# A change to a kernel

A Trainium2 kernel in raw Bass. Each change is traced through the code before it is run; then its result is given, and at the end why.

## The inputs

From the reference program:

~~~python
D_MODEL = 2048
BATCH = 1
SEQ = 256
DEPTH = 2
MEM_LEN = 256
HEAD_DIM = 128
RET_HEADS = 4
RET_WIDTH = RET_HEADS * HEAD_DIM
RET_CHUNK = 128
MLA_HEADS = 4
MLA_NOPE = 128
MLA_ROPE = 64
MLA_V = 128
MLA_Q_RANK = 384
MLA_KV_RANK = 128
MLA_WIDTH = MLA_HEADS * MLA_V
ATTN_BLOCK = 128
MLSTM_HEADS = 4
MLSTM_WIDTH = MLSTM_HEADS * HEAD_DIM
MLSTM_CHUNK = 128
CONV_WIDTH = 4
MEM_HEADS = 4
MEM_WIDTH = MEM_HEADS * HEAD_DIM
MIX_WIDTH = RET_WIDTH + MLA_WIDTH + MLSTM_WIDTH + MEM_WIDTH
ROPE_THETA = 10000.0
LN_EPS = 1e-5
RMS_EPS = 1e-6
DEEPNORM_ALPHA = (2 * DEPTH) ** 0.25
DEEPNORM_BETA = (8 * DEPTH) ** -0.25
IN_SPLITS = (RET_WIDTH, RET_WIDTH, RET_WIDTH,
             MLA_Q_RANK, MLA_KV_RANK, MLA_ROPE,
             MLSTM_WIDTH, MLSTM_WIDTH, MLSTM_WIDTH,
             MLSTM_HEADS, MLSTM_HEADS,
             MEM_WIDTH,
             MIX_WIDTH)
IN_WIDTH = sum(IN_SPLITS)
kernel_name = "hymba_ret_mla_mlstm_deepnorm"
_drawn_inputs = setup_inputs
def setup_inputs(seed: int = 0) -> dict:
    key = jax.random.key(seed)
    ks = jax.random.split(key, 24)
    f32 = jnp.float32
    def nrm(k, shape, std):
        return jax.random.normal(k, shape, f32) * std
    def gain(k, shape):
        return 1.0 + 0.02 * jax.random.normal(k, shape, f32)
    L = DEPTH
    return {
        "x": nrm(ks[0], (BATCH, SEQ, D_MODEL), 1.0),
        "mem": nrm(ks[1], (BATCH, MEM_LEN, D_MODEL), 1.0),
        "positions": jnp.tile(jnp.arange(SEQ, dtype=jnp.int32)[None, :], (BATCH, 1)),
        "w_in": nrm(ks[2], (L, D_MODEL, IN_WIDTH), D_MODEL ** -0.5),
        "ret_norm_g": gain(ks[3], (L, RET_WIDTH)),
        "mla_q_norm_g": gain(ks[4], (L, MLA_Q_RANK)),
        "mla_w_uq": nrm(ks[5], (L, MLA_Q_RANK, MLA_HEADS * (MLA_NOPE + MLA_ROPE)), MLA_Q_RANK ** -0.5),
        "mla_kv_norm_g": gain(ks[6], (L, MLA_KV_RANK)),
        "mla_w_ukv": nrm(ks[7], (L, MLA_KV_RANK, MLA_HEADS * (MLA_NOPE + MLA_V)), MLA_KV_RANK ** -0.5),
        "ml_conv_w": nrm(ks[8], (L, CONV_WIDTH, MLSTM_WIDTH), CONV_WIDTH ** -0.5),
        "ml_conv_b": nrm(ks[9], (L, MLSTM_WIDTH), 0.02),
        "ml_w_q": nrm(ks[10], (L, MLSTM_HEADS, HEAD_DIM, HEAD_DIM), HEAD_DIM ** -0.5),
        "ml_w_k": nrm(ks[11], (L, MLSTM_HEADS, HEAD_DIM, HEAD_DIM), HEAD_DIM ** -0.5),
        "ml_i_bias": nrm(ks[12], (L, MLSTM_HEADS), 0.1),
        "ml_f_bias": jnp.linspace(3.0, 6.0, MLSTM_HEADS, dtype=f32)[None, :] + nrm(ks[13], (L, MLSTM_HEADS), 0.1),
        "ml_skip": gain(ks[14], (L, MLSTM_WIDTH)),
        "ml_norm_g": gain(ks[15], (L, MLSTM_WIDTH)),
        "w_mem_kv": nrm(ks[16], (L, D_MODEL, 2 * MEM_WIDTH), D_MODEL ** -0.5),
        "w_out": nrm(ks[17], (L, MIX_WIDTH, D_MODEL), DEEPNORM_BETA * MIX_WIDTH ** -0.5),
        "ln_g": gain(ks[18], (L, D_MODEL)),
        "ln_b": nrm(ks[19], (L, D_MODEL), 0.02),
    }
def setup_inputs(seed=0):
    import zlib
    import numpy as np
    out = dict(_drawn_inputs(seed))
    spreads = {}
    factors = {'mem': 3.695,
     'ret_norm_g': 8.0,
     'mla_q_norm_g': 8.0,
     'mla_kv_norm_g': 8.0,
     'ml_conv_b': 8.0,
     'ml_i_bias': 64.0,
     'ml_skip': 23.343,
     'ml_norm_g': 8.0,
     'w_mem_kv': 3.553}
    for name, (base, spread) in spreads.items():
        noise = np.random.default_rng([zlib.crc32(name.encode()), seed]).standard_normal(out[name].shape)
        drawn = base * np.exp(spread * noise) if base else spread * noise
        out[name] = __import__('jax').numpy.asarray(drawn.astype(out[name].dtype))
    for name, factor in factors.items():
        out[name] = (out[name] * factor).astype(out[name].dtype)
    return out
~~~

## The kernel

This version passes the check below. Parts that the changes do not touch are left out, as marked.

~~~python
from contextlib import ExitStack
import numpy as np
import concourse.bass as bass
from concourse import mybir
F32 = mybir.dt.float32
F32R = mybir.dt.float32r
I32 = mybir.dt.int32
ALU = mybir.AluOpType
ACT = mybir.ActivationFunctionType
AX = mybir.AxisListType
P = 128
DEPTH = 2
# ... lines 13 to 15 left out
HEADS = 4
HD = 128
NOPE, ROT = 128, 64
QRANK, KVRANK = 384, 128
TAPS = 4
NT = SEQ // P
KT = D_MODEL // P
# ... lines 23 to 42 left out
CHUNKS = [("memv", W, "tok"), *_halves("memk", "lx", "cq"),
# ... lines 44 to 47 left out
NCH = len(CHUNKS)
# ... lines 49 to 53 left out
SPAN = [KT // 2 if layout == "feat" else KT for _, _, layout in CHUNKS]
WIDTH = [2 * w if layout == "feat" else w for _, w, layout in CHUNKS]
SLOT_AT = np.concatenate([[0], np.cumsum(SPAN)]).tolist()
PLACE = [(c, k) for c in range(NCH) for k in range(SPAN[c])]
SLOTS = len(PLACE)
PAIRS = SLOTS // 2
RAW = 4
RING = 5
# ... lines 62 to 70 left out
FR, FM = HD // 2, ROT // 2
# ... lines 72 to 74 left out
def _put(table, slot, *step):
    table.setdefault(slot, []).append(step)
for _j in range(8):
    _put(LATER_PE, 16 + 2 * _j, "xT", _j)
for _h in range(HEADS):
    _put(PE_AT, 69 + 6 * _h, "mem_scores", _h)
    _put(PE_AT, (78, 84, 91, 98)[_h], "mem_pT", _h)
    _put(PE_AT, 153 + 6 * _h, "mla_scores", _h)
# ... lines 83 to 89 stand in the diff
        (119, "ml_out", 0), (121, "ml_out", 1), (127, "ml_out", 2), (129, "ml_out", 3),
        (131, "mla_qr", 0), (132, "mla_qr", 1), (133, "mla_kn", 0), (135, "mla_kn", 1),
        (136, "mla_qn", 0), (138, "mla_qn", 1), (140, "mla_v", 0), (142, "mla_v", 1), (143, "qrT", 0),
        (150, "cellT", 0), (151, "cellT", 1),
        (154, "rqT", 0), (155, "rqT", 1), (170, "rkT", 0), (172, "rkT", 1),
# ... lines 95 to 112 left out
for _s, *_step in [
        (28, "part", "memk", 0), (36, "part", "memk", 1), (44, "part", "lx", 0), (52, "part", "lx", 1),
        (60, "part", "cq", 0), (68, "part", "cq", 1),
        (188, "part", "z3_", 0), (196, "part", "z3_", 1), (204, "part", "z2_", 0), (212, "part", "z2_", 1),
# ... lines 117 to 123 stand in the diff
        (138, "mla_kn", 0), (140, "mla_kn", 1), (141, "mla_qn", 0), (143, "mla_qn", 1),
        (145, "mla_v", 0), (147, "mla_v", 1), (149, "qrT", 0),
        (160, "rqT", 0), (161, "rqT", 1), (176, "rkT", 0), (178, "rkT", 1),
# ... lines 127 to 142 left out
for _h in range(HEADS):
    _put(DVE_AT, 74 + 6 * _h, "mem_max", _h)
    _put(DVE_AT, 76 + 6 * _h, "mem_norm", _h)
    _put(DVE_AT, 85 + 6 * _h + _h // 2, "lo", "mem_pT", _h)
    _put(DVE_AT, 158 + 6 * _h, "mla_max", _h)
    _put(DVE_AT, 160 + 6 * _h, "mla_norm", _h)
for _s, *_step in [
# ... lines 150 to 153 left out
        (221, "joined", "z1_", 0), (229, "joined", "z1_", 1), (237, "joined", "z0_", 0), (245, "joined", "z0_", 1),
        (99, "mem_out", 0), (110, "mem_out", 1),
# ... lines 156 to 165 stand in the diff
        (137, "q_rope", 0), (138, "q_rope", 1),
        (156, "cellT", 0), (157, "cellT", 1),
# ... lines 168 to 193 left out
LAST = NCH - 1
# ... lines 195 to 201 left out
def two_pi_parts():
    first = 6.28125
# ... lines 204 to 206 left out
class Signal:
    def __init__(self, sem, per_layer, before=0, step=1):
        self.sem, self.per_layer, self.before, self.step = sem, per_layer, before, step
    def at(self, layer, i):
        return layer * (self.per_layer * self.step) + (self.before + i + 1) * self.step
def build_trunk(nc, a, out):
    ctx = ExitStack()
    with ctx:
        def sb(name, shape, dt=F32):
            return ctx.enter_context(nc.sbuf_tensor(name, shape, dt))
        def signal(name, per_layer, before=0, step=1):
            return Signal(ctx.enter_context(nc.semaphore(name)), per_layer, before, step)
# ... lines 219 to 228 left out
        raw = sb("raw", [P, RAW, 2 * 512])
        hi, lo = sb("hi", [P, RING, 512], F32R), sb("lo", [P, RING, 512], F32R)
# ... lines 231 to 233 left out
        B, Br = [], []
# ... lines 235 to 264 left out
        memT = [B[i][:, 0:4 * SEQ] for i in range(4)]
        turn1 = B[4][:, 0:NT * (FR + FM)].rearrange("p (i f) -> p i f", i=NT)
        whole = B[4][:, 512:512 + 2 * NT * (FR + FM)].rearrange("p (a i f) -> p a i f", a=2, i=NT)
        angle = B[5][:, 0:2 * NT * (FR + FM)].rearrange("p (a i f) -> p a i f", a=2, i=NT)
        heads = lambda buf: buf[:, 0:1024].rearrange("p (h t) -> p h t", h=HEADS)
        tokens = lambda buf: buf[:, 0:1024].rearrange("p (i w) -> p i w", i=NT)
        mKT, cQT = (heads(Br[0]), heads(Br[8])), (heads(Br[2]), heads(Br[5]))
        mV = (tokens(Br[1]), tokens(Br[9]))
# ... lines 273 to 280 stand in the diff
        lw = B[6][:, 0:1024].rearrange("p (q h e) -> p q h e", q=2, h=HEADS)
        row = [B[6][0:HEADS, r * SEQ:(r + 1) * SEQ] for r in range(4)]
        sigo = rv = B[6][:, 0:1024].rearrange("p (i w) -> p i w", i=NT)
        cqn = B[7][:, 0:NT * 512].rearrange("p (i w) -> p i w", i=NT)
        knT = B[7][:, 0:1024].rearrange("p (h t) -> p h t", h=HEADS)
        cT = B[8][:, 0:1024].rearrange("p (j t) -> p j t", j=4)
        mrow = B[9][:, 0:1024].rearrange("p (h t) -> p h t", h=HEADS)
        qnT = mlao = B[9][:, 0:1024].rearrange("p (h t) -> p h t", h=HEADS)
# ... lines 289 to 306 left out
        tri, big = const[:, K_TRI:K_TRI + TRI], const[:, K_BIG:K_BIG + TRI]
# ... lines 308 to 313 stand in the diff
        acc_read = [signal(f"acc_read{p}", 0, before=2) for p in range(2)]
# ... lines 315 to 317 left out
        job_done = signal("job_done", 0)
        bank_read = [signal(f"bank_read{b}", 0, before=1) for b in range(NBANK)]
        memb_in = [signal(f"mem_in{q}", 0, step=16) for q in range(len(MEM_PIECES))]
        rotary_in, ident_in, const_in = (signal(n, 0, step=16) for n in ("rotary_in", "ident_in", "const_in"))
        x_in = [signal(f"x_in{cb}", 0, step=16) for cb in range(4)]
        raw_head = signal("raw_head", 0, step=16)
        xT_in = [signal(f"xT_in{q}", 0, step=16) for q in range(4)]
# ... lines 325 to 328 left out
        lw_in = signal("lw_in", 1, step=16)
# ... lines 330 to 336 left out
        conv_done, xc_done = signal("conv_done", 1), signal("xc_done", 2)
# ... lines 338 to 364 left out
        def place(l, t, ring):
            if stays(l, t):
                return (ml if ring is hi else mh)[:, t - SLOT_AT[LAST], 0:WIDTH[LAST]]
            return ring[:, t % RING, 0:WIDTH[PLACE[t][0]]]
# ... lines 369 to 373 left out
        def bank(l, job):
            return work[:, bank_of(l, job)[0], :]
        def wait_job(eng, l, *jobs):
            eng.wait_ge(job_done.sem, job_done.at(0, max(JOB[(l, *job)] for job in jobs)))
        def wait_read(eng, l, *jobs):
            last = {}
            for job in jobs:
                b, u = bank_of(l, job)
                last[b] = max(u, last.get(b, 0))
            for b, u in last.items():
# ... lines 384 to 389 stand in the diff
            return divmod(l * NCH + c, 2)
# ... lines 391 to 430 left out
        def _(sp):
            def load_mem(q):
                j, n = MEM_PIECES[q]
                at = j % 2 * 512
                sp.dma_start(memT[j // 2][:, at:at + n * 512], a["mem_t"][:, j * 512:(j + n) * 512])\
                  .then_inc(memb_in[q].sem, 16)
            for l in range(DEPTH):
                for m in range(PAIRS):
                    if l == 0 and m < 3:
                        load_mem(m)
# ... lines 441 to 454 stand in the diff
                    if l == 0 and m in (5, 6, 7, 8):
                        q = m - 5
                        sp.dma_start(Y[:, q * 1024:(q + 1) * 1024], a["x_t"][:, q * 1024:(q + 1) * 1024])\
                          .then_inc(xT_in[q].sem, 16)
                    if l == 0 and m == 9:
                        sp.dma_start(pos[:, :], a["pos"]).then_inc(rotary_in.sem, 16)
                        sp.dma_start(freq[:, :], a["freq"]).then_inc(rotary_in.sem, 16)
                    if l == 0 and m == 14:
                        sp.dma_start(ident, a["ident"]).then_inc(ident_in.sem, 16)
                    if l == 0 and m == 16:
                        sp.dma_start(const[:, :], a["const"]).then_inc(const_in.sem, 16)
                    if l == 0 and m in (64, 68, 72, 76):
                        load_x(sp, (m - 64) // 4)
                    if m == 20:
                        sp.dma_start(B[6][:, 0:1024], a["lw"][l:l + 1, :].rearrange("o (p n) -> p (o n)", p=P))\
                          .then_inc(lw_in.sem, 16)
                    if m == 24:
                        if l == 0:
                            sp.wait_ge(x_lo.sem, x_lo.at(0, 7))
                        else:
                            sp.wait_ge(y_lo.sem, y_lo.at(l - 1, 7))
# ... lines 476 to 479 left out
                    if l == 1 and m == 32:
                        wait_chunk(sp, l, CI["memk1"])
                        sp.dma_start(gb0_place[:, :], a["gb"][0:1, :].partition_broadcast(P).rearrange("p o n -> p (o n)"))\
                          .then_inc(gb0_in.sem, 16)
                    if m == 54:
                        sp.wait_ge(scan_done.sem, scan_done.at(l, 0))
                        sp.dma_start(a["mrow"], row[1]).then_inc(mrow_out.sem, 16)
                    if m == 57:
                        sp.wait_ge(mrow_out.sem, mrow_out.at(l, 0))
                        wait_job(sp, l, ("mem_out", 1))
                        sp.dma_start(B[9][:, 0:1024], a["mrow"].rearrange("h t -> (h t)").partition_broadcast(P))\
                          .then_inc(mrow_in.sem, 16)
                    if l == DEPTH - 1 and m == 136:
                        sp.wait_ge(y_lo.sem, y_lo.at(l, 7))
                        sp.dma_start(Y[:, :], a["gb"][l:l + 1, :].partition_broadcast(P)
                                     .rearrange("p o n -> p (o n)")).then_inc(gb_in.sem, 16)
            for b, (i, n) in enumerate(FINAL):
                if i == 0:
                    sp.wait_ge(finished.sem, b + 1)
                elif b < 2 + BY_MATMUL:
                    sp.wait_ge(copied.sem, b - 2 + 1)
                else:
                    sp.wait_ge(finished.sem, b - BY_MATMUL + 1)
                sp.dma_start(out[i * P:(i + 1) * P, n:n + FINAL_WIDTH[i]], X[:, i, n:n + FINAL_WIDTH[i]])\
                  .then_inc(stored.sem, 16)
            sp.wait_ge(stored.sem, len(FINAL) * 16)
        @block.gpsimd
        def _(pool):
# ... lines 508 to 530 left out
        def _(act):
# ... lines 532 to 538 left out
            def m_hi(j):
                q = max(q for q, (first, _) in enumerate(MEM_PIECES) if first <= j)
                act.wait_ge(memb_in[q].sem, 16)
                act.activation(mh[:, 2 * j:2 * j + 2, :], mem_pair(j), ACT.Copy).then_inc(mem_hi.sem, 1)
            m_hi(0)
            for l in range(DEPTH):
# ... lines 545 to 556 left out
                def x_hi_(j):
                    if l == 0:
                        act.wait_ge(xT_in[j // 2].sem, 16)
                        act.activation(xh[:, 2 * j:2 * j + 2, :], xT0[:, j, :].rearrange("p (k t) -> p k t", k=2),
                                       ACT.Copy).then_inc(x_hi.sem, 1)
# ... lines 562 to 568 left out
                def y_hi_(j):
# ... lines 570 to 575 left out
                    act.activation(y_part(0, j), yT[:, k:k + 2, :], ACT.Copy).then_inc(y_hi.sem, 1)
                def hi_of(name):
                    def go(i):
# ... lines 579 to 587 left out
                        src, part, _, _ = operand(l, name, i)
                        act.activation(part, src, ACT.Copy).then_inc(hi_part.sem, 1)
                    return go
                def part_(name, q):
                    c = CI[f"{name}{q}"]
                    wait_chunk(act, l, c)
                    if (name, q) == ("z3_", 0):
                        wait_read(act, l, ("ml_scores", 3))
                    if (name, q) == ("z2_", 0):
                        wait_job(act, l, ("rkT", 1))
# ... lines 598 to 601 left out
                def mem_exp(h):
# ... lines 603 to 609 left out
                    e.then_inc(free_bank(l, "mem_scores", h), 1)
# ... lines 611 to 616 left out
                def mla_pT(h):
                    wait_job(act, l, ("mla_pT", h), *([("mla_out", 0)] if h >= 2 else []))
                    act.activation(probT[:, h % 2, 0:TRI], bank(l, ("mla_pT", h))[:, 0:TRI], ACT.Copy)\
                       .then_inc(free_bank(l, "mla_pT", h), 1)
                def silu_conv(q):
                    act.wait_ge(conv_done.sem, conv_done.at(l, 0))
                    for j in range(2 * q, 2 * q + 2):
                        s = act.activation(xcT[:, j, :], xcT[:, j, :], ACT.Silu, bias=cols[:, C_CONVB + j:C_CONVB + j + 1])
                    s.then_inc(xc_done.sem, 1)
# ... lines 626 to 645 left out
                def pair(name, dst):
                    def evacuate(i):
                        wait_job(act, l, (name, i))
# ... lines 649 to 659 stand in the diff
                    act.activation(row[2], row[2], ACT.Ln, bias=1.0).then_inc(softplus_done.sem, 1)
                def gate_floor(_):
# ... lines 662 to 671 left out
                def lo_(i):
                    wait_chunk(act, l, CI["lo"])
                    act.activation(sigo[:, i, :], A(l, "lo", i), ACT.Sigmoid).then_inc(acc_sem(l, "lo"), 1)
                def rv_(i):
                    wait_chunk(act, l, CI["rv"])
                    act.activation(rv[:, i, :], A(l, "rv", i), ACT.Copy).then_inc(acc_sem(l, "rv"), 1)
                def kpeT(_):
# ... lines 679 to 682 left out
                    m.then_inc(free_bank(l, "kpeT", 0), 1)
                def mla_v(i):
                    wait_job(act, l, ("mla_v", 1))
                    act.activation(mlaV[:, i, :], bank(l, ("mla_v", i)), ACT.Copy).then_inc(free_bank(l, "mla_v", i), 1)
                def qrT_(_):
                    wait_job(act, l, ("qrT", 0))
                    act.activation(qrT[:, :, :], bank(l, ("qrT", 0)).rearrange("p (j t) -> p j t", j=2), ACT.Copy)\
                       .then_inc(free_bank(l, "qrT", 0), 1)
                def turned(name, dst):
                    def evacuate(i):
                        wait_job(act, l, (name, i))
                        act.activation(dst[:, :, i * P:(i + 1) * P], bank(l, (name, i)).rearrange("p (h t) -> p h t", h=HEADS),
                                       ACT.Copy).then_inc(free_bank(l, name, i), 1)
                    return evacuate
                def silu(g, i):
                    wait_joined(act, l, f"z{g}_", i)
                    act.activation(sums(f"z{g}_", i), sums(f"z{g}_", i), ACT.Silu).then_inc(silu_done.sem, 1)
# ... lines 700 to 719 stand in the diff
            l = DEPTH - 1
            act.wait_ge(ln_pow.sem, ln_pow.at(l, 1))
            act.activation(tmp[:, 0:P], ident, ACT.Copy, scale=ln_rstd[:, 1:2]).then_inc(diag_done.sem, 1)
            for b in range(BY_MATMUL):
                act.wait_ge(scaled.sem, b + 1)
                act.activation(X[:, 1, b * 512:(b + 1) * 512], A_out3(b), ACT.Copy).then_inc(copied.sem, 1)
        @block.tensor
        def _(pe):
# ... lines 728 to 731 left out
            for l in range(DEPTH):
                def take(*job):
                    b, u = bank_of(l, job)
                    stand_alone(pe)
                    pe.wait_ge(bank_read[b].sem, bank_read[b].at(0, u - 1))
                    return work[:, b, :]
# ... lines 738 to 746 left out
                def xT(j):
# ... lines 748 to 754 left out
                    m.then_inc(job_done.sem, 1)
                def mem_scores(h):
# ... lines 757 to 762 left out
                    m.then_inc(job_done.sem, 1)
                def mem_pT(h):
# ... lines 765 to 771 left out
                    m.then_inc(job_done.sem, 1)
                def mem_out(q):
                    wait_acc_read(pe, l, CI["memv"])
                    wait_read(pe, l, ("mem_pT", 2 * q), ("mem_pT", 2 * q + 1))
                    o = take("mem_out", q)
                    for h in (2 * q, 2 * q + 1):
                        for kt in range(2):
                            m = product(o[:, (h % 2) * 256:(h % 2 + 1) * 256],
                                        both(mV, lambda x: x[:, kt, h * HD:(h + 1) * HD]),
# ... lines 781 to 801 stand in the diff
                    o = take("gateT", 0)
# ... lines 803 to 806 left out
                    m.then_inc(job_done.sem, 1)
                def gate_cols(_):
                    pe.wait_ge(scan_done.sem, scan_done.at(l, 0))
                    pe.wait_ge(floor_done.sem, floor_done.at(l, 0))
                    o = take("gate_cols", 0)
# ... lines 812 to 816 left out
                    m.then_inc(job_done.sem, 1)
                def cT_(i):
# ... lines 819 to 822 left out
                    m.then_inc(job_done.sem, 1)
                def kpeT(_):
                    pe.wait_ge(kpe_done.sem, kpe_done.at(l, 0))
                    o = take("kpeT", 0)
                    for i in range(NT):
                        m = turn(o[:, i * P:(i + 1) * P], krr[:, i, :])
                    m.then_inc(job_done.sem, 1)
                def causal_scores(o, kT_, qT_, h):
                    pe.matmul(o[:, 0:256], kT_[:, h, 0:P], qT_[:, h, :], start=True, stop=True)
# ... lines 832 to 839 stand in the diff
                    wait_read(pe, l, ("ml_scores", h))
                    o = take("ml_out", h)
                    pt, e = probT[:, h % 2, :], HD + 1
                    pe.matmul(o[:, 0:e], pt[:, 0:P], lv1[:, 0, h, :], start=True, stop=True)
                    pe.matmul(o[:, e:2 * e], pt[:, P:2 * P], lv1[:, 0, h, :], start=True, stop=False)
                    pe.matmul(o[:, e:2 * e], pt[:, 2 * P:3 * P], lv1[:, 1, h, :], start=False, stop=True)\
                      .then_inc(job_done.sem, 1)
                def mla_qr(i):
# ... lines 848 to 853 left out
                    m.then_inc(job_done.sem, 1)
                def mla_kn(q):
# ... lines 856 to 859 left out
                    m.then_inc(job_done.sem, 1)
                def mla_qn(q):
# ... lines 862 to 866 left out
                    m.then_inc(job_done.sem, 1)
                def mla_v(i):
                    o = take("mla_v", i)
                    product(o.rearrange("p (h e) -> p h e", h=HEADS), both(ckvp, lambda x: x[:, i * P:(i + 1) * P]),
                            both(wukvp, lambda x: x[:, :, 1, :])).then_inc(job_done.sem, 1)
                def qrT_(_):
# ... lines 873 to 877 left out
                    m.then_inc(job_done.sem, 1)
                def cellT(q):
# ... lines 880 to 885 left out
                    m.then_inc(job_done.sem, 1)
                def mla_scores(h):
# ... lines 888 to 897 left out
                    m.then_inc(job_done.sem, 1)
                def mla_pT(h):
# ... lines 900 to 903 left out
                    m.then_inc(job_done.sem, 1)
                def mla_out(q):
# ... lines 906 to 914 left out
                    m.then_inc(job_done.sem, 1)
                def turn_heads(name, src):
                    def turned(i):
                        pe.wait_ge(roped.sem, roped.at(l, i + (2 if name == "rkT" else 0)))
# ... lines 919 to 921 left out
                        m.then_inc(job_done.sem, 1)
                    return turned
                def ret_scores(h):
                    if h == 0:
                        wait_read(pe, l, ("rqT", 0), ("rqT", 1), ("rkT", 0), ("rkT", 1))
                        stand_alone(pe)
                    causal_scores(take("ret_scores", h), rkT, rqT, h).then_inc(job_done.sem, 1)
                def ret_out(q):
# ... lines 930 to 937 left out
                    m.then_inc(job_done.sem, 1)
                def retT_(q):
                    wait_read(pe, l, ("ret_out", q))
                    o = take("retT", q)
                    for h in (2 * q, 2 * q + 1):
                        for i in range(NT):
                            m = turn(o[:, (h % 2) * 256 + i * P:(h % 2) * 256 + (i + 1) * P],
# ... lines 945 to 951 stand in the diff
                         "mla_scores": mla_scores, "mla_pT": mla_pT, "mla_out": mla_out,
                         "rqT": turn_heads("rqT", rqt), "rkT": turn_heads("rkT", rkt),
                         "ret_scores": ret_scores, "ret_out": ret_out, "retT": retT_}
                for t in range(SLOTS if l < DEPTH - 1 else SLOT_AT[LAST]):
                    c, k = PLACE[t]
# ... lines 957 to 972 left out
                    if layout == "tok":
# ... lines 974 to 977 left out
                        pe.wait_ge(lo_done.sem, lo_done.at(l, t))
# ... lines 979 to 981 left out
                    else:
# ... lines 983 to 988 left out
                        pe.wait_ge(lo_done.sem, lo_done.at(l, t))
# ... lines 990 to 999 left out
            wait_acc_free(pe, l, LAST)
            for i in range(NT):
                o, q = acc[:, p, i, 0:w], slice(i * P, (i + 1) * P)
                for k in range(KT):
# ... lines 1004 to 1009 left out
                    if i == 0:
                        pe.wait_ge(lo_done.sem, lo_done.at(l, t))
                    m = pe.matmul(o, ah, place(l, t, lo), start=False, stop=k == KT - 1)
                m.then_inc(first_rows.sem if i == 0 else tile_used.sem, 1 if i == 0 else KT)
            wait_acc_read(pe, l, LAST - 1)
# ... lines 1015 to 1023 left out
        def _(dve):
# ... lines 1025 to 1032 left out
            dve.sem_inc(lo_done.sem, 2 * RAW)
            links = [0]
            def link(ins):
                ins.then_inc(dve_own.sem, 1)
# ... lines 1037 to 1048 stand in the diff
                dve.tensor_tensor(ml[:, 2 * j:2 * j + 2, :], mem_pair(j), mh[:, 2 * j:2 * j + 2, :].bitcast(F32),
                                  ALU.subtract).then_inc(mem_lo.sem, 1)
# ... lines 1051 to 1054 left out
            for l in range(DEPTH):
                def angles_(n):
                    turns, magic = 1.0 / (2.0 * np.pi), 12582912.0
# ... lines 1058 to 1068 left out
                    if n in (4, 5, 6):
                        src = turn1.unsqueeze(1).to_broadcast([P, 2, NT, FR + FM]) if n == 4 else angle
# ... lines 1071 to 1074 left out
                def x_lo_(j):
                    dve.wait_ge(x_hi.sem, x_hi.at(l, j))
                    src, part = xT0[:, j, :].rearrange("p (k t) -> p k t", k=2), xh[:, 2 * j:2 * j + 2, :].bitcast(F32)
                    if l:
# ... lines 1079 to 1084 left out
                        m.then_inc(free_bank(l, "xT", j), 1)
                        wait_read(dve, l, ("xT", j))
                        src = tmp[:, :].rearrange("p (k t) -> p k t", k=2)
                    dve.tensor_tensor(xl[:, 2 * j:2 * j + 2, :], src, part, ALU.subtract).then_inc(x_lo.sem, 1)
# ... lines 1089 to 1106 left out
                def memv(i):
                    wait_chunk(dve, l, CI["memv"])
                    src, part, rest, free = operand(l, "memv", i)
                    link(dve.tensor_copy(part, src))
                    dve.tensor_tensor(rest, src, part.bitcast(F32), ALU.subtract).then_inc(free, 1)
                def lo_of(name, i):
                    dve.wait_ge(hi_part.sem, hi_part.at(l, HI_STEPS.index((name, i))))
                    src, part, rest, free = operand(l, name, i)
                    dve.tensor_tensor(rest, src, part.bitcast(F32), ALU.subtract).then_inc(free, 1)
# ... lines 1116 to 1128 left out
                def out_pair(name, dst):
                    def evacuate(q):
                        wait_job(dve, l, (name, q))
                        dve.tensor_copy(dst[:, 2 * q:2 * q + 2, :], bank(l, (name, q)).rearrange("p (j t) -> p j t", j=2))\
                           .then_inc(free_bank(l, name, q), 1)
                    return evacuate
                def conv(s):
# ... lines 1136 to 1141 left out
                    for tap in (2 * tap0, 2 * tap0 + 1):
# ... lines 1143 to 1145 left out
                        else:
                            m = dve.scalar_tensor_tensor(xcT[:, j, :], LX[:, j, tap:tap + SEQ], wcol, xcT[:, j, :],
                                                         ALU.mult, ALU.add)
                            if (j, tap) == (3, 3):
                                m.then_inc(conv_done.sem, 1)
# ... lines 1151 to 1172 left out
                def kpe_rope(_):
                    dve.wait_ge(tables.sem, 1)
                    for i in range(NT):
                        src = small[:, i, 0:ROT].rearrange("p (a f) -> p a f", a=2)
                        t1 = tmp[:, i * P:i * P + ROT].rearrange("p (a f) -> p a f", a=2)
                        t2 = tmp[:, i * P + ROT:i * P + P].rearrange("p (a f) -> p a f", a=2)
                        dve.tensor_tensor(t1, src, cos[:, i, FR:].unsqueeze(1).to_broadcast([P, 2, FM]), ALU.mult)
                        link(dve.tensor_tensor(t2, src[:, ::-1, :], sin[:, :, i, FR:], ALU.mult))
                    for i in range(NT):
                        t1, t2 = tmp[:, i * P:i * P + ROT], tmp[:, i * P + ROT:i * P + P]
                        m = dve.tensor_tensor(krr[:, i, :].rearrange("p (d e) -> p d e", d=2),
                                              t1.unsqueeze(1).to_broadcast([P, 2, ROT]),
# ... lines 1185 to 1191 stand in the diff
                    link(dve.tensor_scalar(row[1], o[0:HEADS, SEQ:2 * SEQ], cols[0:HEADS, C_FB:C_FB + 1], None, ALU.add))
                    dve.sem_inc(free_bank(l, "gateT", 0), 1)
                    dve.scalar_tensor_tensor(row[2], row[1], -1.0, row[1], ALU.mult, ALU.max).then_inc(gate_abs.sem, 1)
                def gate_scan(_):
                    link(dve.tensor_scalar(row[1], row[1], 0.0, None, ALU.min))
                    dve.wait_ge(softplus_done.sem, softplus_done.at(l, 0))
                    link(dve.tensor_tensor_scan(row[3], row[1], row[2], 0.0, ALU.add, ALU.subtract))
                    link(dve.tensor_tensor(row[0], row[0], row[3], ALU.subtract))
# ... lines 1200 to 1206 stand in the diff
                def ones(_):
                    wait_job(dve, l, ("mem_scores", HEADS - 1))
                    dve.memset(lv1[:, :, :, HD:HD + 1], 1.0).then_inc(ones_done.sem, 1)
                def cT_(i):
                    wait_job(dve, l, ("cT", i))
                    dve.tensor_tensor(cT[:, :, i * P:(i + 1) * P], bank(l, ("cT", i)).rearrange("p (j t) -> p j t", j=4),
                                      cols[:, C_CG:C_CG + 4].unsqueeze(2).to_broadcast([P, 4, P]), ALU.mult)\
                       .then_inc(free_bank(l, "cT", i), 1)
                def gate_cols(_):
                    wait_job(dve, l, ("gate_cols", 0))
                    dve.tensor_copy(gcol[:, :, :], bank(l, ("gate_cols", 0))[:, 0:4 * HEADS].rearrange("p (g h) -> p g h", g=4))\
                       .then_inc(free_bank(l, "gate_cols", 0), 1)
                def ml_gap(h):
# ... lines 1220 to 1223 left out
                    if h >= 2:
                        wait_read(dve, l, ("ml_scores", h - 2))
# ... lines 1226 to 1230 left out
                def ml_weigh(h):
                    wait_job(dve, l, ("ml_scores", h), *([("ml_out", h - 2)] if h >= 2 else []))
                    dve.wait_ge(decay_done.sem, decay_done.at(l, h))
                    dve.scalar_tensor_tensor(probT[:, h % 2, 0:TRI], bank(l, ("ml_scores", h))[:, 0:TRI], HEAD_SCALE,
                                             gap[:, h % 2, :], ALU.mult, ALU.mult).then_inc(free_bank(l, "ml_scores", h), 1)
                def ml_out(h):
                    wait_job(dve, l, ("ml_out", h), ("ml_scores", HEADS - 1))
# ... lines 1238 to 1245 left out
                    m.then_inc(free_bank(l, "ml_out", h), 1)
                def cell_gate(i):
                    wait_acc_read(dve, l, CI["lo"])
# ... lines 1249 to 1267 left out
                def cellT(q):
# ... lines 1269 to 1273 left out
                    m.then_inc(free_bank(l, "cellT", q), 1)
# ... lines 1275 to 1281 left out
                def q_rope(i):
                    wait_job(dve, l, ("mla_qr", i))
                    link(rope(qr[:, i, :], bank(l, ("mla_qr", i))[:, 0:HEADS * ROT], cos[:, i, FR:], sin[:, :, i, FR:], FM))
                    dve.sem_inc(free_bank(l, "mla_qr", i), 1)
# ... lines 1286 to 1297 left out
                def mla_max(h):
                    wait_job(dve, l, ("mla_scores", h), *([("mla_pT", h - 2)] if h >= 2 else []))
                    dve.tensor_tensor(prob[:, h % 2, 0:TRI], bank(l, ("mla_scores", h))[:, 0:TRI], tri, ALU.add)\
                       .then_inc(free_bank(l, "mla_scores", h), 1)
# ... lines 1302 to 1348 left out
                def gate(g, i):
                    src = {3: memo, 2: mls, 1: mlao, 0: retT}[g]
# ... lines 1351 to 1393 left out
            for i in range(NT):
                if i == 0:
                    dve.wait_ge(first_rows.sem, 1)
                else:
                    wait_chunk(dve, l, LAST)
# ... lines 1399 to 1449 left out
def kernel(**inputs):
# ... lines 1451 to 1464 left out
    def columns(l):
        col = lambda v: v.reshape(-1, P).T
        bias = lambda v: np.concatenate([v, np.zeros(P - HEADS, v.dtype)])[:, None]
        return np.concatenate([col(g["ret_norm_g"][l]), col(g["mla_q_norm_g"][l]), col(g["mla_kv_norm_g"][l]),
                               col(g["ml_conv_w"][l].reshape(-1)), col(g["ml_conv_b"][l]), col(g["ml_skip"][l]),
                               col(g["ml_norm_g"][l]), bias(g["ml_i_bias"][l]), bias(g["ml_f_bias"][l]),
                               col(g["ln_g"][l - 1]), col(g["ln_b"][l - 1])], 1).reshape(-1)
    arrays = {
        "x": g["x"].reshape(SEQ, D_MODEL),
        "pos": np.ascontiguousarray(g["positions"].reshape(NT, P).T),
        "x_t": np.ascontiguousarray(g["x"][0].T.reshape(KT, P, SEQ).transpose(1, 0, 2).reshape(P, -1)),
# ... lines 1476 to 1482 stand in the diff
        **constants(),
# ... lines 1484 to 1486 left out
    for name, v in arrays.items():
        v = np.ascontiguousarray(v)
# ... lines 1489 to 1495 left out
~~~

## The check

Each version is built for the chip and then run in the instruction-level simulator with its race detector on. The run must end, and the outputs must be finite and agree with the reference within bounds. A version can fail by a data race, a semaphore race, a deadlock, NaN or inf, wrong values, a read of memory that it has not written, or a refusal by the build. The simulator fills memory that was never written with NaN and refuses most reads of bytes that still belong to an earlier tile.

## Change 1, to the kernel above

~~~diff
--- before.py
+++ after.py
@@ -83,7 +83,7 @@
     _put(PE_AT, 162 + 6 * _h, "mla_pT", _h)
 for _s, *_step in [
         (92, "mem_out", 0), (105, "mem_out", 1),
-        (64, "ml_fold", 0), (88, "ml_q", 0), (89, "ml_q", 1),
+        (88, "ml_q", 0), (88, "ml_q", 1), (89, "ml_k", 0), (91, "ml_k", 1),
         (91, "gateT", 0), (104, "gate_cols", 0),
         (105, "cT", 0), (107, "cT", 1), (108, "kpeT", 0),
         (110, "ml_scores", 0), (112, "ml_scores", 1), (119, "ml_scores", 2), (121, "ml_scores", 3),
@@ -117,7 +117,7 @@
         (220, "part", "z1_", 0), (228, "part", "z1_", 1), (236, "part", "z0_", 0), (244, "part", "z0_", 1),
         (30, "memk", 0), (38, "memk", 1),
         (65, "silu_conv", 0), (66, "silu_conv", 1), (62, "cq", 0), (70, "cq", 1), (84, "akv", 0), (85, "akv", 1),
-        (67, "ml_fold", 0), (93, "ml_q", 0), (94, "ml_q", 1),
+        (93, "ml_q", 0), (94, "ml_q", 1), (95, "ml_k", 0), (95, "ml_k", 1),
         (97, "softplus", 0), (100, "gate_floor", 0), (100, "aq", 0), (101, "aq", 1),
         (111, "ml_decay", 0), (112, "ml_decay", 1), (113, "kpeT", 0), (119, "ml_decay", 2), (120, "ml_decay", 3),
         (116, "lv", 0), (117, "lv", 1), (122, "wukv", 0), (124, "wukv", 1), (126, "ckvT", 0), (132, "lo", 0), (133, "lo", 1),
@@ -156,10 +156,10 @@
         (123, "lo", "wukv", 0), (125, "lo", "wukv", 1), (128, "lo", "ckvT", 0),
         (31, "lo", "memk", 0), (39, "lo", "memk", 1), (63, "lo", "cq", 0), (71, "lo", "cq", 1),
         (86, "rms", 0), (88, "ckv", 0), (89, "kpe_rope", 0),
-        (96, "gates", 0), (98, "gate_scan", 0), (100, "ones", 0),
+        (96, "gates", 0), (98, "gate_scan", 0), (101, "skip", 0), (100, "ones", 0),
         (102, "rms", 1), (103, "cqn", 0), (104, "cqn", 1), (110, "cT", 0), (113, "cT", 1), (109, "gate_cols", 0),
         (111, "ml_gap", 0), (112, "ml_gap", 1), (119, "ml_gap", 2), (120, "ml_gap", 3),
-        (115, "ml_weigh", 0), (117, "ml_weigh", 1), (124, "ml_weigh", 2), (126, "ml_weigh", 3), (126, "skip", 0),
+        (115, "ml_weigh", 0), (117, "ml_weigh", 1), (124, "ml_weigh", 2), (126, "ml_weigh", 3),
         (127, "ml_out", 0), (128, "ml_out", 1), (132, "ml_out", 2), (134, "ml_out", 3),
         (136, "cell_gate", 0), (137, "cell_gate", 1), (139, "cell_stats", 0), (140, "cell_stats", 1),
         (142, "cell_norm", 0), (144, "cell_norm", 1),
@@ -273,8 +273,7 @@
         lv1 = B[0][:, 0:NT * HEADS * (HD + 1)].rearrange("p (i h e) -> p i h e", i=NT, h=HEADS)
         rqT, mlaV, memo = heads(B[0]), tokens(B[1]), heads(B[2])
         LX = B[3][:, 0:4 * (SEQ + PAD)].rearrange("p (j t) -> p j t", j=4)
-        rkT = B[3][:, 0:1024].rearrange("p (h t) -> p h t", h=HEADS)
-        qk = B[3][:, 0:512].rearrange("p (h d) -> p h d", h=HEADS)
+        lkT = rkT = B[3][:, 0:1024].rearrange("p (h t) -> p h t", h=HEADS)
         xcT = mls = B[4][:, 0:1024].rearrange("p (h t) -> p h t", h=HEADS)
         lqT = retT = B[5][:, 0:1024].rearrange("p (h t) -> p h t", h=HEADS)
         cell = B[5][:, 0:1024].rearrange("p (i w) -> p i w", i=NT)
@@ -308,6 +307,7 @@
         acc = ctx.enter_context(nc.psum_tensor("acc", [P, 2, 2, 512], F32))
         work = ctx.enter_context(nc.psum_tensor("work", [P, NBANK, 512], F32))
         raw_full = [signal(f"raw_full{s}", PAIRS // RAW, step=16) for s in range(RAW)]
+        raw_tail = [signal(f"raw_tail{n}", 0, step=16) for n in range(RAW)]
         hi_done = signal("hi_done", SLOTS)
         lo_done = signal("lo_done", SLOTS, before=2 * RAW)
         tile_used = signal("tile_used", SLOTS, before=RING)
@@ -384,6 +384,18 @@
                 eng.wait_ge(bank_read[b].sem, bank_read[b].at(0, u))
         def free_bank(l, *job):
             return bank_read[bank_of(l, job)[0]].sem
+        def raw_place(l, m):
+            n = m - SLOT_AT[LAST] // 2
+            first = 512 if l == DEPTH - 1 and 0 <= n < RAW else 0
+            return raw[:, m % RAW, first:]
+        def raw_in(l, m):
+            n = m - SLOT_AT[LAST] // 2
+            if l == DEPTH - 1 and n >= RAW:
+                return raw_tail[n - RAW].sem, 16
+            return raw_full[m % RAW].sem, raw_full[m % RAW].at(l, m // RAW)
+        def raw_free_after(l, m):
+            n = m - SLOT_AT[LAST] // 2
+            return m - (RAW if l < DEPTH - 1 or n < 0 else 3 * RAW if n < RAW else 2 * RAW)
         def wait_chunk(eng, l, c):
             eng.wait_ge(tile_used.sem, tile_used.at(l, SLOT_AT[c + 1] - 1))
         def acc_turn(l, c):
@@ -441,14 +453,14 @@
                     if l == 0 and m == 4:
                         load_mem(3)
                         load_mem(4)
-                    sp.wait_ge(lo_done.sem, lo_done.at(l, 2 * m + 1 - 2 * RAW))
+                    sp.wait_ge(lo_done.sem, lo_done.at(l, 2 * raw_free_after(l, m) + 1))
                     at, w = pair_at(m)
                     src = a["w"][l:l + 1, at:at + 2 * P * w].rearrange("o (p n) -> p (o n)", p=P)
                     if l == 0 and m == 0:
                         sp.dma_start(raw[:, 0, 0:w], src[:, 0:w]).then_inc(raw_head.sem, 16)
                         sp.dma_start(raw[:, 0, w:2 * w], src[:, w:2 * w]).then_inc(raw_full[0].sem, 16)
                     else:
-                        sp.dma_start(raw[:, m % RAW, 0:2 * w], src).then_inc(raw_full[m % RAW].sem, 16)
+                        sp.dma_start(raw_place(l, m)[:, 0:2 * w], src).then_inc(raw_in(l, m)[0], 16)
                     if m == 4:
                         sp.dma_start(cols[:, :], a["cols"][l:l + 1, :].rearrange("o (p n) -> p (o n)", p=P))\
                           .then_inc(cols_in.sem, 16)
@@ -649,11 +661,6 @@
                         act.activation(dst[:, 2 * i:2 * i + 2, :], bank(l, (name, i)).rearrange("p (j t) -> p j t", j=2),
                                        ACT.Copy).then_inc(free_bank(l, name, i), 1)
                     return evacuate
-                def ml_fold(_):
-                    wait_job(act, l, ("ml_fold", 0))
-                    act.wait_ge(conv_done.sem, conv_done.at(l, 0))
-                    act.activation(qk[:, :, :], bank(l, ("ml_fold", 0)).rearrange("p (h d) -> p h d", h=HEADS), ACT.Copy)\
-                       .then_inc(free_bank(l, "ml_fold", 0), 1)
                 def softplus(_):
                     act.wait_ge(gate_abs.sem, gate_abs.at(l, 0))
                     link(act.activation(row[2], row[2], ACT.Exp, scale=-1.0))
@@ -700,20 +707,20 @@
                 steps = {"m_hi": m_hi, "normalise": normalise, "rotary": rotary, "x_hi": x_hi_, "y_hi": y_hi_, "memk": hi_of("memk"), "wukv": hi_of("wukv"), "ckvT": hi_of("ckvT"),
                          "cq": hi_of("cq"), "part": part_, "mem_exp": mem_exp, "mem_pT": hi_of("mem_pT"),
                          "mla_exp": mla_exp, "mla_pT": mla_pT, "silu_conv": silu_conv, "akv": akv, "aq": aq,
-                         "ml_q": pair("ml_q", lqT), "ml_fold": ml_fold, "softplus": softplus,
+                         "ml_q": pair("ml_q", lqT), "ml_k": pair("ml_k", lkT), "softplus": softplus,
                          "gate_floor": gate_floor, "ml_decay": ml_decay, "lv": lv, "lo": lo_, "rv": rv_,
                          "kpeT": kpeT, "mla_kn": pair("mla_kn", knT), "mla_qn": pair("mla_qn", qnT),
                          "mla_v": mla_v, "qrT": qrT_, "rqT": turned("rqT", rqT), "rkT": turned("rkT", rkT),
                          "silu": silu}
                 for t in range(SLOTS):
-                    w, s = WIDTH[PLACE[t][0]], (t // 2) % RAW
+                    w = WIDTH[PLACE[t][0]]
                     if l == 0 and t == 0:
                         act.wait_ge(raw_head.sem, 16)
                     elif t % 2 == 0 or (l == 0 and t == 1):
-                        act.wait_ge(raw_full[s].sem, raw_full[s].at(l, t // 2 // RAW))
+                        act.wait_ge(*raw_in(l, t // 2))
                     if not stays(l, t):
                         act.wait_ge(tile_used.sem, tile_used.at(l, t - RING))
-                    act.activation(place(l, t, hi), raw[:, s, (t % 2) * w:(t % 2 + 1) * w], ACT.Copy)\
+                    act.activation(place(l, t, hi), raw_place(l, t // 2)[:, (t % 2) * w:(t % 2 + 1) * w], ACT.Copy)\
                        .then_inc(hi_done.sem, 1)
                     for name, *args in ACT_STEPS[l].get(t, ()):
                         steps[name](*args)
@@ -781,21 +788,17 @@
                                         both((pTh, pTl), lambda x: x[:, h % 2, kt * 256:(kt + 1) * 256]),
                                         start=kt == 0, stop=kt == 1)
                     m.then_inc(job_done.sem, 1)
-                def ml_fold(_):
-                    pe.wait_ge(lw_in.sem, lw_in.at(l, 0))
-                    o = take("ml_fold", 0)
-                    for h in range(HEADS):
-                        m = pe.matmul(o[:, h * HD:(h + 1) * HD], lw[:, 0, h, :], lw[:, 1, h, :], start=True, stop=True)
-                    m.then_inc(job_done.sem, 1)
-                def ml_q(q):
-                    if q == 0:
-                        wait_read(pe, l, ("ml_fold", 0))
-                    pe.wait_ge(xc_done.sem, xc_done.at(l, q))
-                    o = take("ml_q", q)
-                    for h in (2 * q, 2 * q + 1):
-                        m = pe.matmul(o[:, (h % 2) * 256:(h % 2 + 1) * 256], qk[:, h, :], xcT[:, h, :],
-                                      start=True, stop=True)
-                    m.then_inc(job_done.sem, 1)
+                def ml_proj(name, which):
+                    def project(q):
+                        if q == 0:
+                            pe.wait_ge(lw_in.sem, lw_in.at(l, 0))
+                        pe.wait_ge(xc_done.sem, xc_done.at(l, q))
+                        o = take(name, q)
+                        for h in (2 * q, 2 * q + 1):
+                            m = pe.matmul(o[:, (h % 2) * 256:(h % 2 + 1) * 256], lw[:, which, h, :], xcT[:, h, :],
+                                          start=True, stop=True)
+                        m.then_inc(job_done.sem, 1)
+                    return project
                 def gateT(_):
                     pe.wait_ge(ident_in.sem, 16)
                     wait_acc_read(pe, l, CI["akv"])
@@ -832,8 +835,8 @@
                     return pe.matmul(o[:, 256:TRI], kT_[:, h, P:2 * P], qT_[:, h, P:2 * P], start=True, stop=True)
                 def ml_scores(h):
                     if h == 0:
-                        wait_read(pe, l, ("ml_q", 0), ("ml_q", 1))
-                    causal_scores(take("ml_scores", h), xcT, lqT, h).then_inc(job_done.sem, 1)
+                        wait_read(pe, l, ("ml_q", 0), ("ml_q", 1), ("ml_k", 0), ("ml_k", 1))
+                    causal_scores(take("ml_scores", h), lkT, lqT, h).then_inc(job_done.sem, 1)
                 def ml_out(h):
                     if h == 0:
                         wait_acc_read(pe, l, CI["lv"])
@@ -945,7 +948,7 @@
                                      retn[:, i, h * HD:(h + 1) * HD])
                     m.then_inc(job_done.sem, 1)
                 steps = {"xT": xT, "mem_scores": mem_scores, "mem_pT": mem_pT, "mem_out": mem_out,
-                         "ml_fold": ml_fold, "ml_q": ml_q, "gateT": gateT,
+                         "ml_q": ml_proj("ml_q", 0), "ml_k": ml_proj("ml_k", 1), "gateT": gateT,
                          "gate_cols": gate_cols, "cT": cT_, "kpeT": kpeT,
                          "ml_scores": ml_scores, "ml_out": ml_out, "mla_qr": mla_qr, "mla_kn": mla_kn,
                          "mla_qn": mla_qn, "mla_v": mla_v, "qrT": qrT_, "cellT": cellT,
@@ -1037,12 +1040,12 @@
                 links[0] += 1
                 dve.wait_ge(dve_own.sem, links[0])
             def take_lo(l, t):
-                w, s = WIDTH[PLACE[t % SLOTS][0]], (t // 2) % RAW
+                w = WIDTH[PLACE[t % SLOTS][0]]
                 dve.wait_ge(hi_done.sem, hi_done.at(l, t))
                 if not stays(l, t):
                     dve.wait_ge(tile_used.sem, tile_used.at(l, t - RING))
                 at = (l + t // SLOTS, t % SLOTS)
-                dve.tensor_tensor(place(*at, lo), raw[:, s, (t % 2) * w:(t % 2 + 1) * w],
+                dve.tensor_tensor(place(*at, lo), raw_place(at[0], at[1] // 2)[:, (t % 2) * w:(t % 2 + 1) * w],
                                   place(*at, hi).bitcast(F32), ALU.subtract).then_inc(lo_done.sem, 1)
             def m_lo(j):
                 dve.wait_ge(mem_hi.sem, j + 1)
@@ -1185,7 +1188,7 @@
                                               t2.unsqueeze(1).to_broadcast([P, 2, ROT]), ALU.add)
                     m.then_inc(kpe_done.sem, 1)
                 def gates(_):
-                    wait_job(dve, l, ("gateT", 0), ("ml_fold", 0))
+                    wait_job(dve, l, ("gateT", 0), ("ml_k", 1))
                     dve.wait_ge(cols_in.sem, cols_in.at(l, 0))
                     o = bank(l, ("gateT", 0))
                     dve.tensor_scalar(row[0], o[0:HEADS, 0:SEQ], cols[0:HEADS, C_IB:C_IB + 1], None, ALU.add)
@@ -1200,7 +1203,7 @@
                     link(dve.tensor_tensor_scan(row[1], row[0], row[0], 0.0, ALU.max, ALU.max))
                     dve.tensor_tensor(row[3], row[3], row[1], ALU.add).then_inc(scan_done.sem, 1)
                 def skip(_):
-                    wait_job(dve, l, ("ml_scores", HEADS - 1))
+                    wait_job(dve, l, ("ml_k", 1))
                     for j in range(4):
                         m = dve.tensor_scalar(mls[:, j, :], xcT[:, j, :], cols[:, C_SKIP + j:C_SKIP + j + 1], None, ALU.mult)
                     m.then_inc(skip_done.sem, 1)
@@ -1476,7 +1479,7 @@
         "mem_t": np.ascontiguousarray(g["mem"][0].T.reshape(KT, P, MEM_LEN).transpose(1, 0, 2).reshape(P, -1)),
         "w": np.stack([stream(l) for l in range(DEPTH)]),
         "cols": np.stack([columns(l) for l in range(DEPTH)]),
-        "lw": np.stack([np.stack([g["ml_w_q"][l], g["ml_w_k"][l]]).transpose(3, 0, 1, 2).reshape(-1) for l in range(DEPTH)]),
+        "lw": np.stack([np.stack([g["ml_w_q"][l], g["ml_w_k"][l]]).transpose(2, 0, 1, 3).reshape(-1) for l in range(DEPTH)]),
         "wuq": np.stack([g["mla_w_uq"][l].reshape(3, P, -1).transpose(1, 0, 2).reshape(-1) for l in range(DEPTH)]),
         "wukv": np.stack([g["mla_w_ukv"][l].reshape(-1) for l in range(DEPTH)]),
         "gb": np.concatenate([g["ln_g"], g["ln_b"]], 1),
~~~

### Trace

1. The hunks, in order.
- PE_AT drops `ml_fold` at 64, moves `ml_q` 1 from 89 to 88 and adds `ml_k` 0/1 at 89 and 91.
- ACT_AT drops `ml_fold` at 67 and adds `ml_k` 0/1 at 95.
- DVE_AT moves `skip` from 126 to 101.
- `qk` goes; `lkT` shares B[3] with `LX` and `rkT`.
- `raw_tail` is four new semaphores.
- `raw_place`, `raw_in` and `raw_free_after` choose the half of `raw`, the semaphore and the reuse wait.
- The SP loop uses these three; the ACT hi copy uses `raw_in` and `raw_place`, DVE `take_lo` only `raw_place`.
- ACT `ml_fold` is removed.
- PE `ml_fold`/`ml_q` become `ml_proj`; `ml_scores` reads `lkT`.
- `gates` and `skip` wait for `ml_k` 1.
- Host array `lw` is transposed as (2,0,1,3).

2. Is the arithmetic preserved? `lw` is built from [2, 4, 128, 128], indexed (which, h, in, out). The new order is [in, which, h, out], matching `"p (q h e) -> p q h e"`. `matmul(o, lw[:, which, h, :], xcT[:, h, :])` gives W.T @ x, so out[e,t] = sum over d of W[d,e] x[d,t]. Formerly `lw` held [out, which, h, in], the fold gave Wq Wk.T, and scores were x Wq Wk.T x.T. With `causal_scores(..., lkT, lqT, h)` the product is the same. Shapes per job are 2 heads x 256 = 512 fp32, one bank. Values agree.

3. Does writing `lkT` into B[3] destroy `LX` while the convolution still reads it? `pair("ml_k", lkT)` begins with `wait_job(act, l, (name, i))`. The PE job ran after `pe.wait_ge(xc_done.sem, ...)`, and `silu_conv` waited `conv_done`, which the (3,3) tap increments. The vector queue is FIFO and that tap is the final one shown, so the write is behind the reads of `LX`. The removed `conv_done` wait of `ml_fold` is replaced by this chain. The later `rkT` write to B[3] waits job `rkT`, which the PE issues after the `ml_scores` jobs, and the Trainium skill's TensorE page says matmuls complete in program order.

4. `skip` writes `mls`, which is `xcT` in place (B[4]). Who still reads `xcT` at slot 101? Only the projections among the printed readers: `ml_scores` now takes `lkT`. `wait_job(dve, l, ("ml_k", 1))` covers the last projection, since `ml_k` 1 (91) follows `ml_q` 0, 1 (88) and `ml_k` 0 (89) in issue order. That reuse is ordered.

5. `gates` writes `row[0]` over B[6], where `lw` lives. The last reader of `lw` is now `ml_k` 1, and `wait_job(dve, l, ("gateT", 0), ("ml_k", 1))` waits for it. PE reads `lw` after `lw_in` at `q == 0` of both names. No write by another printed name of B[6] falls between 64 and 88 in the schedule. Settled on the printed lines.

6. Can the bank rotation stall? `bank_of` and NBANK's value are left out. Taking four work banks beside the four of `acc`, the order near there is ml_q0, ml_q1, ml_k0, mem_pT2, ml_k1, gateT, mem_out0. `ml_k` 1 at 91 would need the evacuation of `ml_q` 0 at ACT 93; ACT's copy for 93 needs `tile_used.at(l, 93 - 5)`, tile 88, already used when PE is at 91. `gateT` needs ACT 94 and tile 89; `mem_out` 0 at 92 needs ACT 95 and tile 90. No cycle shows in printed lines.

7. Now the tail of `raw`. Let M0 = `SLOT_AT[LAST] // 2` and l = 1. LAST is held in `ml`, whose columns are 256 wide for `mem`, so w is presumably 256 and a pair takes 512 columns. For n = 0..3 `raw_place` gives columns 512 to 1024; for n = 4..7 columns 0 to 512. The chunk list lines are left out, so the width of the pairs M0-8..M0-1 is not shown; with w = 256 there they fill 0 to 512 only.

8. Is memory reuse sound? Pair M0 waits for pair M0-12, the last that could fill the upper half when the previous chunk is eight narrow pairs. Pair M0+4 waits for M0-4, the last in the lower half of that slot. ACT and DVE read through the same `raw_place`, with offsets (t%2)*256. Under that width the bytes do not overlap.

9. Is each semaphore still tied to one DMA in flight? Follow slot s = M0 % 4. Pair M0-4 is issued after `lo_done` of pair M0-8, on `raw_full[s]`. Pairs M0-3, M0-2, M0-1 are issued after pairs M0-7, M0-6, M0-5. Pair M0 then waits `raw_free_after` = M0-12, already satisfied, so SP issues it at once. `raw_in(1, M0)`: n = 0 is below RAW, so the semaphore is again `raw_full[s]`, with another 16.

10. Has the DMA of M0-4 landed by then? The strongest `lo_done` SP has waited for is that of pair M0-5. Nothing printed makes SP wait for M0-4's data or for its reader. So two DMAs are in flight on `raw_full[s]`, M0-4 and M0. ACT waits `act.wait_ge(*raw_in(l, t // 2))` with value at(1, (M0-4)//4) for M0-4; an increment of pair M0 can help meet it. In numbers, if the value before is V, the wait is for V+16, and both transfers contribute toward V+32.

11. Does queue order rescue it? Both go out from SP. The Trainium skill's DMA page says completion is not FIFO per issuing engine, and warns that two DMAs in flight sharing one semaphore can satisfy the earlier wait before the earlier data landed; it asks for one semaphore per in-flight slot. The kernel follows this in `memb_in[q]` and `x_in[cb]`.

12. Does the same hold for n = 1..3 and n = 4..7? Pairs M0+1..M0+3 share `raw_full` with M0-3..M0-1 and wait only for M0-11..M0-9: the same overlap. Pairs M0+4..M0+7 use `raw_tail[0..3]`, one DMA each, waited at 16, so those are clean. The new semaphores cover the second four of the tail and leave the first four on the shared ones.

13. Before the change each pair waited for `2 * m + 1 - 2 * RAW`, that is pair m-4, whose `lo_done` proves the earlier DMA landed. That ordering is lost for the first four tail pairs only.

14. Weighing: projections, aliases, `skip`, `gates` and the host layout hold. The fault met first is the wait on `raw_full` for pair M0-4, which the increments of pair M0 can meet. The remaining doubt is whether the detector treats same-queue DMA increments as ordered. A secondary possibility is a data race in `raw` if the previous chunk is wider than 256, which unseen lines decide. The forecast is a semaphore race in the last layer.

Verdict before the run: it fails with a semaphore race (chance of passing: 27 in 100).

### Result

The version failed with a semaphore race.

~~~text
SemaphoreRace: SP (I-719) increments semaphore 100:raw_full0 from 1248 to 1264 and is not ordered after Activation (I-2816)'s wait for it >= 1248, which can be met by SP (I-711) (incremented it to 1248) and also by this update: on hardware the wait may pass after either.
~~~

## Trying a fix

Steps 9 to 12 found it: on `raw_full0`, I-711 is likely pair M0-4, raising it to 1248, and I-719 pair M0, raising it to 1264. `raw_in` must give the first four tail pairs `raw_tail`; the last four, ordered by `raw_free_after`, can return to `raw_full`.

~~~diff
--- before.py
+++ after.py
@@ -391,7 +391,8 @@
         def raw_in(l, m):
             n = m - SLOT_AT[LAST] // 2
-            if l == DEPTH - 1 and n >= RAW:
-                return raw_tail[n - RAW].sem, 16
-            return raw_full[m % RAW].sem, raw_full[m % RAW].at(l, m // RAW)
+            if l == DEPTH - 1 and 0 <= n < RAW:
+                return raw_tail[n].sem, 16
+            skipped = 1 if l == DEPTH - 1 and n >= RAW else 0
+            return raw_full[m % RAW].sem, raw_full[m % RAW].at(l, m // RAW - skipped)
         def raw_free_after(l, m):
             n = m - SLOT_AT[LAST] // 2
~~~

Pairs M0 to M0+3 now each own a semaphore. Pairs M0+4 to M0+7 increment `raw_full` only after `lo_done` of M0-4 to M0-1, hence after the scalar engine's waits for those. One skipped use makes their count `m // RAW - 1`, so 1264 for M0+4. No semaphore is added. What may still show is an overlap in `raw`, if the chunk before the last is wider than 256, or a later fault in the tail. Chance of passing: 88 in 100.

The patched version passed the check.

The run found no increment of `raw_full` or `raw_tail` left unordered with a wait that did not count it; it was simulated, not run on a chip. The patch cures the fault, keeps the early issue in `raw_place` and `raw_free_after`, adds no wait and gives up no overlap. The forecast's 1264 for M0+4 follows from the message's 1248 if I-711 is pair M0-4; the lines that would fix the pair numbers are left out. No other printed place needs mending.

## Why change 1 failed

The rule behind the message: an increment that a wait did not count, but by which the wait can also be met, must be ordered after that wait, or after the increments that it counted.

Before the change SP waited for `2 * m + 1 - 2 * RAW`, the `lo_done` of pair m-4. That wait guarded the bytes of `raw` and also kept one DMA in flight per `raw_full` semaphore.

A chip would be exposed: the Trainium skill's DMA page says that two in-flight DMAs on one semaphore can satisfy the earlier wait before its data land, seen on trn2 as stale reads. This kernel on a chip: not run.

The trace in hindsight. The forecast was right. Steps 9 to 11 decided it.

Step 13 is false: "That ordering is lost for the first four tail pairs only". Pairs n = 4..7 lose it too, since they wait for m-8 instead of m-4. In the failing version their separate `raw_tail` semaphores kept them clean. In the patched version they are back on `raw_full`, whose previous user in their slot is pair m-8, the very pair that they wait for.

Step 14's doubt about same-queue increments is settled: the detector does not treat them as ordered. Its second suspicion, a data race in `raw`, is not borne out: the patched version keeps `raw_place` and `raw_free_after` and passes. Step 6 guessed four work banks and steps 7 and 8 a width of 256; the lines that fix these are left out.

To carry over. When a change lets a DMA be issued earlier by relaxing a buffer-reuse wait, check whether that wait also kept two DMAs on one semaphore from being in flight together. If it did, give each relaxed transfer a semaphore of its own, or one on which its increment is ordered after every earlier wait or after the increments that such a wait counted.
